# A change to a kernel

A Trainium2 kernel in raw Bass. Each change is traced through the code before it is run; then its result is given, and at the end why.

## The inputs

From the reference program:

~~~python
D_MODEL = 1024
BATCH = 1
SEQ = 512
DEPTH = 1
DEC_BATCH = 8
DEC_SEQ = 8
PAST_LEN = 2048
PAGE_SIZE = 128
NORM_EPS = 1e-6
SSM_D_INNER = 2 * D_MODEL
SSM_HEAD_DIM = 64
SSM_N_HEADS = SSM_D_INNER // SSM_HEAD_DIM
SSM_N_GROUPS = 8
SSM_D_STATE = 128
SSM_CONV_WIDTH = 4
SSM_CONV_DIM = SSM_D_INNER + 2 * SSM_N_GROUPS * SSM_D_STATE
SSM_BC_WIDTH = SSM_N_GROUPS * SSM_D_STATE
SSM_CHUNK = 128
ATTN_HEAD_DIM = 64
ATTN_N_HEADS = D_MODEL // ATTN_HEAD_DIM
ATTN_N_KV_HEADS = 4
ATTN_Q_PER_KV = ATTN_N_HEADS // ATTN_N_KV_HEADS
ATTN_Q_WIDTH = ATTN_N_HEADS * ATTN_HEAD_DIM
ATTN_KV_WIDTH = ATTN_N_KV_HEADS * ATTN_HEAD_DIM
WINDOW = 128
ROPE_THETA = 10000.0
PEER_N_KEYS = 128
PEER_N_EXPERTS = PEER_N_KEYS * PEER_N_KEYS
PEER_HEADS = 8
PEER_QUERY_DIM = 128
PEER_HALF_DIM = PEER_QUERY_DIM // 2
PEER_TOPK = 16
PEER_BLOCK = 128
IN_SPLIT_SIZES = (SSM_D_INNER, SSM_CONV_DIM, SSM_N_HEADS, ATTN_Q_WIDTH, ATTN_KV_WIDTH, ATTN_KV_WIDTH, D_MODEL, D_MODEL)
~~~

The reference program's inputs, by name, type and shape:

~~~text
x_prompt: float32 [1, 512, 1024]
x_sample: float32 [8, 8, 1024]
state_conv: float32 [1, 8, 3, 4096]
state_ssm: float32 [1, 8, 32, 64, 128]
cache_k_window: float32 [1, 8, 128, 4, 64]
cache_v_window: float32 [1, 8, 128, 4, 64]
norm_mix_w: float32 [1, 1024]
w_in: float32 [1, 1024, 9760]
conv_w: float32 [1, 4, 4096]
conv_b: float32 [1, 4096]
dt_bias: float32 [1, 32]
a_log: float32 [1, 32]
d_skip: float32 [1, 32]
ssm_norm_w: float32 [1, 2048]
w_ssm_out: float32 [1, 2048, 1024]
attn_sinks: float32 [1, 16]
w_attn_out: float32 [1, 1024, 1024]
w_out: float32 [1, 1024, 1024]
norm_ffn_w: float32 [1, 1024]
peer_w_q: float32 [1, 1024, 1024]
peer_sub_keys: float32 [1, 2, 128, 64]
peer_u: float32 [1, 16384, 1024]
peer_v: float32 [1, 16384, 1024]
norm_final_w: float32 [1024]
~~~

## The kernel

This version passes the check below. Parts that the changes do not touch are left out, as marked.

~~~python
from contextlib import ExitStack
import concourse.bass as bass
from concourse import mybir
import numpy as np
F32 = mybir.dt.float32
F32R = mybir.dt.float32r
BF16 = mybir.dt.bfloat16
U32 = mybir.dt.uint32
ALU = mybir.AluOpType
ACT = mybir.ActivationFunctionType
AX = mybir.AxisListType
P = 128
D = 1024
# ... lines 14 to 20 left out
NC = CHUNKS + 1
# ... lines 22 to 36 left out
SU = NC * NG
HALF_D = INNER // 2
WIN = 128
EXPERTS = 16384
ET = EXPERTS // P
# ... lines 42 to 48 stand in the diff
N_XBC = 1
N_GS = N_XBC + CX
N_Z = N_GS + GS_E
N_QKV = N_Z + CI
N_GT = N_QKV + 12
N_ATT = N_GT + GT_N
N_SSM = N_ATT + KD
N_SSL = N_SSM + 2 * GS_B
# ... lines 57 to 63 stand in the diff
TURNS = DT // (4 * QUADS)
BLOCKS = DT // TB
BTURNS = TURNS // BLOCKS
# ... lines 67 to 73 left out
N_LU = N_GU + BLOCKS * BLOCK_U
N_V = N_PQ + PH + ET
N_ALL = N_V + ET
U_ROUTE = 2 * PH - 2 + AHEAD_U
# ... lines 78 to 94 stand in the diff
P_SSL = P_SSM + GS_B
P_OUT = P_SSL + 2 * (KD - GS_B)
P_PQ = P_OUT + KD
P_SHIFT = N_PQ - P_PQ
# ... lines 99 to 101 left out
C_N = C_SEL + NB
# ... lines 103 to 105 left out
class Idx:
    def __init__(self, base, i=0, stride=0):
        self.b, self.i, self.s = base, i, stride
        self.par = base % 2
        if isinstance(i, int):
            base, i, stride = base + i * stride, 0, 0
        self.v = base + i * stride if stride else base
        self.half = base // 2 + i * (stride // 2) if stride else base // 2
        self.first = not stride and base < 2
        self.quart = ((self.v if isinstance(self.v, int) else self.b) - N_V) // 4 + i * (stride // 4)
def plus(n, k):
    return Idx(n.b + k, n.i, n.s)
# ... lines 118 to 124 stand in the diff
    def mark(self, ins):
        ins.then_inc(self.sem, 1)
        self.n += 1
# ... lines 128 to 131 left out
    def link(self, ins):
        self.mark(ins)
        self.wait()
    def enter(self, i, first, per):
        self.total, self.per = self.base + self.n, per
        self.base, self.n = i * per + (self.total - first * per), 0
    def leave(self, turns):
        assert self.n == self.per, (self.n, self.per)
        self.base, self.n = self.total + turns * self.per, 0
# ... lines 141 to 154 left out
def dram(t, i):
    if isinstance(i, int):
        return t[i]
    return t[bass.ds(i, 1)].rearrange("a p c -> (a p) c")
def dram3(t, i):
    if isinstance(i, int):
        return t[:, i]
    return t[:, bass.ds(i, 1)].rearrange("p a i t -> (p a) i t")
def build(nc, xT, wt, pu, pv, consts, params, fin_row, subk, conv_in, ropes, amask, smask, s_in, kct, kc, vc,
          yT, y_rows, conv_p, conv_s, ssm_p, ssm_s, kw_p, vw_p, kw_s, vw_s):
    g_dram = nc.dram_tensor("gates_dense", [P, BLOCKS, P, TB], F32).ap()
    acum_dram = nc.dram_tensor("decay_sums", [NC, NH, P], F32).ap()
    act_dram = nc.dram_tensor("activations", [ET, P, DT], F32).ap()
# ... lines 168 to 174 stand in the diff
        edge = [base]
        def region(nbytes):
            at_ = edge[0]
            edge[0] += (nbytes + 31) // 32 * 32
            assert edge[0] <= nc.sbuf_usable_end, edge[0]
            return [at_, at_ + nbytes]
        def put(reg, name, shape, dt=F32):
            size = 4 * int(np.prod(shape[1:]))
            t = nc.alloc_sbuf_tensor_at(name, shape, dt, offset=reg[0])
            reg[0] += (size + 31) // 32 * 32
            assert reg[0] <= reg[1], name
            return t
# ... lines 187 to 190 left out
            return r + [r[0]]
        raw_r, split_r = fixed(2 * 4096), fixed(4 * 4096)
        h_r = fixed(2 * 18432)
# ... lines 194 to 200 stand in the diff
        HL = put(h_r, "h_lo", [P, KD, T], F32R)
        X = put(x_r, "x", [P, KD, T])
        C = put(misc, "consts_sb", [P, C_N])
# ... lines 204 to 214 left out
        IDX = put(misc, "row_idx", [P, ROWS_N], U32)
        SG = put(misc, "row_gate", [P, ROWS_N])
        DOT = put(misc, "row_dot", [P, ROWS_N])
# ... lines 218 to 313 left out
        TIH = put(p_r, "top_idx_head", [P, NC, 2, TOPK], U32)
# ... lines 315 to 323 left out
        PCK = put(p_r, "pick", [P, PH, TOPK], U32)
# ... lines 325 to 328 left out
        EIJ = put(p_r, "expert_parts", [P, 3, PH * TOPK])
        SUM = put(p_r, "gate_sum", [P, 2, PH])
        g_r = over(r3)
        ACCS = put(over(r3), "row_acc", [P, D])
        HSB = nc.alloc_sbuf_tensor_at("h_rows_b", [P, D], F32, offset=r3[2] + 4 * D)
        ACCB = nc.alloc_sbuf_tensor_at("row_acc_b", [P, D], F32, offset=r3[2] + 4 * D)
        OJ = [put(g_r, f"onehot_j{i}", [P, 4, P]) for i in range(QUADS)]
        AI = [put(g_r, f"onehot_i{i}", [P, 4, P]) for i in range(QUADS)]
        HS = put(g_r, "h_rows", [P, D])
        GR = [put(g_r, f"row{i}", [P, D]) for i in range(4)]
        GR += [nc.alloc_sbuf_tensor_at(f"row{i}", [P, D], F32, offset=sk_at + 4096 * (i - 4))
               for i in range(4, RING)]
        gb_r = [over(r1)[0], r2[1]]
# ... lines 342 to 352 stand in the diff
        hu_r = over(r2)
        UH = put(hu_r, "weighted_hi", [P, KD, T], F32R)
        UL = put(hu_r, "weighted_lo", [P, KD, T], F32R)
        ACH = [put(e_r, f"act_hi{i}", [P, DT], F32R) for i in range(4)]
        ACL = [put(e_r, f"act_lo{i}", [P, DT], F32R) for i in range(4)]
        GE = [put(e_r, f"gelu{i}", [P, DT]) for i in range(4)]
        G4 = [put(e_r, f"g_tiles{i}", [P, BLOCKS, 4 * TB]) for i in range(2)]
# ... lines 360 to 376 left out
        def sem(name):
            return ctx.enter_context(nc.semaphore(name))
# ... lines 379 to 383 left out
        bcast_in = [sem(f"bcast_in{i}") for i in range(4)]
        acum_copied, rows_out, e2_in, e2_ready = [
# ... lines 386 to 392 stand in the diff
            sem(n) for n in ("row_used", "dots_done", "dot_gelu", "rows_done", "rows_turned")]
        sums_ready, added, sqf_ready, tok_std = [sem(n) for n in ("sums_ready", "added", "sqf_ready", "tok_std")]
        squares_summed, inv_spread, scaled, y_half = [
            sem(n) for n in ("squares_summed", "inv_spread", "scaled", "y_half")]
        act_out = [sem(f"act_out{i}") for i in range(2)]
        g_out = [sem(f"g_out{i}") for i in range(2)]
        raw_in = [sem(f"raw_in{i}") for i in range(2)]
        stored, ssm_stored = sem("stored"), sem("ssm_stored")
        hi_done, split_ready, tile_done = sem("hi_done"), sem("split_ready"), sem("tile_done")
# ... lines 402 to 412 left out
        cb_ready, act_own, e_ready, ec_ready, ce_ready, mt_ready = [
            sem(n) for n in ("cb_ready", "act_own", "e_ready", "ec_ready", "ce_ready", "mt_ready")]
# ... lines 415 to 434 left out
            sem(n) for n in ("score_ready", "score_copied", "head_done")]
        gmax, gexp, parts_ready, parts_turned, routed = [
# ... lines 437 to 443 stand in the diff
        def _(sp):
            def load(n, src):
                if not n.first:
                    sp.wait_ge(split_ready, n.v - 1)
                sp.dma_start(raw[n.par][:, :], src).then_inc(raw_in[n.par], 16)
# ... lines 449 to 451 left out
            for k in range(2):
                load(Idx(k), dram(wt, k))
            ahead = (N_GS + 3) // 2
# ... lines 455 to 537 left out
            for b in range(SB):
                rows = slice(b * SL, (b + 1) * SL)
                sp.dma_start(kw_s[b, WIN - SL:WIN, :], ktok[rows, 2 * P:4 * P]).then_inc(stored, 16)
                sp.dma_start(vw_s[b, WIN - SL:WIN, :], VK[rows, NC, :]).then_inc(stored, 16)
            load(Idx(N_GT + 4), dram(wt, N_GT + 4))
            with sp.Fori((N_GT + 5) // 2, N_V // 2) as i:
                for k in range(2):
# ... lines 545 to 565 stand in the diff
                if k == 2:
                    sp.wait_ge(y_half, 1)
                else:
# ... lines 569 to 571 left out
        def _(pool):
            def low(n):
                slot = slot_of(n)
# ... lines 575 to 577 left out
                pool.tensor_tensor(lo, raw[n.par][:, :], hi.bitcast(F32), ALU.subtract).then_inc(split_ready, 1)
            def rows(g):
# ... lines 580 to 583 left out
                else:
                    q = g - ROWS
                    (table, s), b = ((pu, ROWS + q) if q < B_DOTS else (pv, slot_at(q))), q % RING_V
                    pool.wait_ge(row_used, ROWS if q < RING_V else g + 1 - RING_V)
# ... lines 588 to 634 left out
            for g in range(NG):
                low(Idx(N_QKV + 4 + g))
                pool.wait_ge(zsq_ready, 2 * g + 2)
                pool.tensor_tensor(SQG[:, g, :], SQG[:, g, :], TMP[g % 2][:, :], ALU.add).then_inc(zsq_added, 1)
# ... lines 639 to 665 left out
            pool.dma_start(parts_dram[:, :, :, :].rearrange("t c l s -> t c (l s)"),
                           EIJ[DT - (CHUNKS - 1) * P:DN - (CHUNKS - 1) * P, :, :]).then_inc(b_moved, 16)
            for t in range(TURNS):
                for x in range(TURN_ROWS[t]):
                    rows(RING + sum(TURN_ROWS[:t]) + x)
                if t == 0:
                    pool.wait_ge(b_moved, 16)
                    for l in range(LANES):
                        pool.dma_start(EIB[l * NB:(l + 1) * NB, :, :], parts_dram[:, :, l, :]).then_inc(b_moved, 16)
# ... lines 675 to 683 left out
        def _(pe):
            def project(n, p, xh, xl, k0=0, first=True, last=True, l0=0, parts=None, landed=0, bank=None, turn=None, free=None):
                slot = slot_of(n)
                bank = 2 * p.par if bank is None else bank
                pe.wait_ge(split_ready, n.v + 1)
                if first and not p.first:
                    pe.wait_ge(slot_used[p.par], p.half if free is None else free)
                for k in range(KD):
                    if parts is not None:
                        pe.wait_ge(parts, landed + k + 1)
# ... lines 694 to 701 left out
                mm.then_inc(tile_done, 1)
            def project_pair(n, p):
                for j in range(2):
                    pe.wait_ge(split_ready, plus(n, j).v + 1)
                for k in range(KD):
                    pe.wait_ge(h_ready, KD + k + 1)
                    for j in range(2):
                        slot, par = slot_of(plus(n, j)), plus(p, j).par
# ... lines 710 to 714 left out
                        if k == KD - 1:
                            mm.then_inc(tile_done, 1)
# ... lines 717 to 844 left out
            def project_z(m, past=None, past_at=None, new=None, new_at=(), new_from=0, cb=None):
                n = Idx(N_Z + m)
                slot = slot_of(n)
# ... lines 848 to 886 left out
            def gate_raw(n, h, ps, sem):
                slot = slot_of(n)
# ... lines 889 to 922 left out
            slot = slot_of(n)
# ... lines 924 to 1055 left out
            slot = slot_of(n)
# ... lines 1057 to 1103 left out
            def single(n):
                p, slot = plus(n, -P_SHIFT), slot_of(n)
# ... lines 1106 to 1114 left out
            def single_pair(n):
# ... lines 1116 to 1119 left out
                for k in range(KD):
                    pe.wait_ge(h_ready, 3 * KD + k + 1)
                    for j in range(2):
                        slot, p = slot_of(plus(n, j)), plus(n, j - P_SHIFT)
# ... lines 1124 to 1126 left out
                        if k == KD - 1:
                            mm.then_inc(tile_done, 1)
# ... lines 1129 to 1170 left out
            def gates(t, quads, first=False):
                for k in quads:
                    pe.wait_ge(hot_ready, t * QUADS + (k + 1))
                    pe.wait_ge(hot_act, t * QUADS + (k + 1))
                    if not first:
                        pe.wait_ge(g_copied, t * QUADS + (k + 1 - QUADS))
# ... lines 1177 to 1201 left out
            pe.wait_ge(g_copied, TURNS * QUADS)
# ... lines 1203 to 1212 left out
            def down(n, v, first=False):
                s = slot_of(n)
                b = (n.b - N_V) % 4
                pe.wait_ge(split_ready, n.v + 1)
                pe.wait_ge(act_ready, v + 1)
# ... lines 1218 to 1225 left out
                mm.then_inc(tile_done, 1)
# ... lines 1227 to 1240 left out
            pe.wait_ge(split_ready, N_ALL)
            pe.wait_ge(act_ready, ET)
            pe.wait_ge(row_used, ROWS + B_ADDS + B_DOTS)
# ... lines 1244 to 1260 left out
        def _(act):
# ... lines 1262 to 1267 left out
            def weighted_high(w0, k):
                act.activation(UH[:, k, :], X[:, k, :], ACT.Copy, scale=Q[:, w0 + k:w0 + k + 1]).then_inc(hh_ready, 1)
# ... lines 1270 to 1275 left out
            def norm_high(turn):
                for k in range(KD):
                    act.wait_ge(hn_ready, turn * KD + k + 1)
                    act.activation(HH[:, k, :], TMP[k % 2][:, :], ACT.Copy).then_inc(hh_ready, 1)
# ... lines 1280 to 1282 left out
            def high(n, lag=2):
                slot = slot_of(n)
                if slot > 3:
                    lag = n.v + 1 - N_PQ if n.v > 3 else 0
                if lag:
                    act.wait_ge(tile_done, n.v - lag + 1)
# ... lines 1289 to 1295 stand in the diff
            touch()
            for k in range(KD):
                if k % 2 == 0:
# ... lines 1299 to 1324 left out
            def fill(n, m, k, first=False):
                if not first:
                    if not (isinstance(n.v, int) and n.v == N_XBC + 2):
                        high(plus(n, 2))
                    else:
                        act.wait_ge(tile_done, n.v + 1)
# ... lines 1331 to 1333 left out
                else:
                    act.wait_ge(tile_done, N_XBC + 2)
# ... lines 1336 to 1374 left out
            act.activation(ACT_[:, SEQ:T], PS[5][0:NH, 0:NS], ACT.Copy).then_inc(acum_copied, 1)
# ... lines 1376 to 1384 left out
            def take_early(t, h):
                act.wait_ge((ga_half, tile_done)[h], (t, N_GS + t)[h] + 1)
                act.activation(early_half(t, h), PS[2 - 2 * t + h][:, 0:HT], ACT.Copy).then_inc(ga_used, 1)
# ... lines 1388 to 1400 left out
            def exps(u):
# ... lines 1402 to 1411 left out
                ins.then_inc(act_own, 1)
                act.wait_ge(act_own, u + 1)
# ... lines 1414 to 1416 left out
            def take_b(j):
# ... lines 1418 to 1422 left out
                act.activation(BTK[0:L, 2 * q:2 * q + 2, :],
                               PS[0 if c == CHUNKS and q > 1 else 3][0:L, 0:2 * P].rearrange("p (g n) -> p g n", g=2),
                               ACT.Copy).then_inc(b_taken, 1)
            def z_tile(m):
                if m >= 2:
                    act.wait_ge(yz_ready, m - 1)
                for h in range(2):
                    act.wait_ge((z_half, tile_done)[h], (m, N_Z + m)[h] + 1)
                    act.activation(TMP[m % 2][:, h * HT:(h + 1) * HT], PS[2 + h][:, 0:HT], ACT.Silu)\
                        .then_inc(zs_ready, 1)
                    if m % 2 == 0 and h == (m == 0):
                        act.wait_ge(off_ready, m + 2)
                        act.activation(PAST[:, :], past_bank(m // 2)[:, :], ACT.Copy).then_inc(past_copied, 1)
# ... lines 1436 to 1570 left out
            def gate(n, p, buf, tiles, sem=None, value=None):
                high(plus(n, 2))
                if sem is not None:
                    act.wait_ge(sem, value)
                halves(TMP[buf], p, ACT.Sigmoid).then_inc(slot_used[p.par], 1)
                for k in range(1, tiles):
                    high(plus(n, 2 + k))
            def rinv_back(g, k):
                act.dma_start(RB[k][:, :], zinv_dram[g:g + 1, :].to_broadcast([P, T]) if isinstance(g, int) else
                              zinv_dram[bass.ds(g, 1), :].to_broadcast([P, T])).then_inc(bcast_in[k], 16)
# ... lines 1581 to 1587 left out
            def gate_back(m, k):
                act.dma_start(TMP[k][:, :], dram(ga_dram, m)).then_inc(ga_back[k], 16)
# ... lines 1590 to 1632 left out
            act.wait_ge(tile_done, N_OUT)
# ... lines 1634 to 1648 left out
            def queries(n, h, k):
                high(plus(n, 2))
                act.wait_ge(score_ready, h - 1)
                halves(QP[k], plus(n, -P_SHIFT), ACT.Copy).then_inc(slot_used[n.par], 1)
            def early(n, u, ahead=False):
                p, k = plus(n, -P_SHIFT), u.par
                if ahead:
                    act.wait_ge(tile_done, n.v + 1)
                else:
                    high(plus(n, 2))
                if not u.first:
                    act.wait_ge(act_out[k], u.half * 16)
                act.activation(TMP[k][:, 0:DT], PS[2 * p.par][:, 0:DT], ACT.Gelu).then_inc(slot_used[p.par], 1)
                act.wait_ge(slot_used[p.par], p.half + 1)
                act.dma_start(dram(act_dram, u.v), TMP[k][:, 0:DT]).then_inc(act_out[k], 16)
# ... lines 1664 to 1694 left out
            def gate_exp(r, L=P):
                for k in range(ROUTE_U):
                    if k == (ROUTE_U - 2 if isinstance(r, int) else ROUTE_U // 2):
                        act.wait_ge(gmax, r + 1)
                        act.activation(EIJ[0:L, 2, :], EIJ[0:L, 2, :], ACT.Exp).then_inc(gexp, 1)
# ... lines 1700 to 1703 left out
            act.activation(HS[:, D // 2:D], PS[5][:, :], ACT.Copy).then_inc(hs_done, 1)
# ... lines 1705 to 1707 left out
            def hots(t, k):
# ... lines 1709 to 1712 left out
                ins.then_inc(act_own, 1)
                act.wait_ge(act_own, t * QUADS + (SU + k + 1))
# ... lines 1715 to 1721 left out
            def gates_out(b, buf, q):
                part = slice(q * ET // 4, (q + 1) * ET // 4)
                act.wait_ge(g_copied, (b + 1) * (BTURNS * QUADS))
                act.dma_start(dram3(g_dram, b)[:, part, :], GB[buf][:, part, :]).then_inc(g_out[buf], 16)
            def g_block(b, buf, first, base, stride, i, before, last=False):
                if not first:
                    act.wait_ge(g_out[buf], (b - buf) * 32)
                for t in range(BTURNS):
                    for k in range(QUADS):
                        act.wait_ge(g_ready, b * (BTURNS * QUADS) + (QUADS * t + k + 1))
                        out = GB[buf][:, :, 16 * t + 4 * k:16 * t + 4 * k + 4]
                        act.activation(out, PS[4 + k][:, :].rearrange("p (i t) -> p i t", t=4), ACT.Copy)\
                            .then_inc(g_copied, 1)
                        if not last or t < BTURNS - 1:
# ... lines 1736 to 1743 stand in the diff
            with act.Fori(0, BLOCKS // 2 - 1) as i:
                g_block(i * 2 + 1, 1, False, BLOCK_U, 2 * BLOCK_U, i, i * 2)
# ... lines 1746 to 1756 stand in the diff
                    gates_out(BLOCKS - 1, (BLOCKS - 1) % 2, k)
                if k == 3:
                    act.wait_ge(rows_turned, 1)
                    act.activation(ACCS[:, 0:D // 2], PS[4][:, :], ACT.Copy)
# ... lines 1761 to 1803 stand in the diff
                        ahead(i, m, j)
            def weigh(k):
                act.activation(YO[:, k, :], X[:, k, 0:DN], ACT.Copy, scale=Q[:, Q_FIN + k:Q_FIN + k + 1])\
# ... lines 1807 to 1818 left out
            act.activation(ROW_STD, ROW_SUM, ACT.Sqrt, bias=Q[:, Q_EPS:Q_EPS + 1], scale=1.0 / D).then_inc(tok_std, 1)
# ... lines 1820 to 1829 left out
            act.activation(RINV[:, 0:DN], PS[5][:, 0:DN], ACT.Copy).then_inc(scaled, 1)
# ... lines 1831 to 1838 left out
        def _(dve):
# ... lines 1840 to 1847 left out
            def split(hi, lo, src):
                own.link(dve.tensor_copy(hi, src))
                return dve.tensor_tensor(lo, src, hi.bitcast(F32), ALU.subtract)
            def norm_h(turn, src, w0, scale_first):
# ... lines 1852 to 1854 left out
                for k in range(KD + 1):
# ... lines 1856 to 1860 left out
                    if k:
                        dve.wait_ge(hh_ready, done + k)
                        dve.tensor_tensor(HL[:, k - 1, :], TMP[(k - 1) % 2][:, :], HH[:, k - 1, :].bitcast(F32),
                                          ALU.subtract).then_inc(h_ready, 1)
                    if k in (1, (4, 2)[turn]):
                        scale_first(int(k > 1))
            def weighted_low(turn, w0, k):
                dve.wait_ge(hh_ready, k + (2 * turn * KD + 1))
                w = Q[:, w0 + k:w0 + k + 1] if isinstance(k, int) else Q[:, bass.ds(k + w0, 1)]
                dve.scalar_tensor_tensor(at(UL, k), at(X, k), w, at(UH, k).bitcast(F32),
                                         ALU.mult, ALU.subtract).then_inc(h_ready, 1)
            def add_square(turn, k):
# ... lines 1873 to 1876 left out
                dve.tensor_tensor(s[1], s[1], s[0], ALU.add).then_inc(sq_added, 1)
# ... lines 1878 to 1889 left out
            def scale_tile(j):
                dve.wait_ge(tile_done, j + 1)
# ... lines 1892 to 2260 left out
            def merge(n, p, m, k, sem, value):
                dve.wait_ge(tile_done, n.v + 1)
# ... lines 2263 to 2268 left out
                split(at(MH, m), at(ML, m), TMP[k][:, :]).then_inc(merged, 1)
# ... lines 2270 to 2282 left out
            def residual(i, k):
                n, p = Idx(N_OUT + k, i, 2), Idx(P_OUT + k, i, 2)
                dve.wait_ge(tile_done, n.v + 1)
                x = at(X, i * 2 + k)
                halves(p, x, x, ALU.add).then_inc(slot_used[p.par], 1)
# ... lines 2288 to 2304 left out
            def scale_query(j):
                n, p = Idx(N_PQ + j), Idx(P_PQ + j)
                dve.wait_ge(tile_done, n.v + 1)
                halves(p, QP[j], RINV, ALU.mult).then_inc(slot_used[p.par], 1)
            norm_h(1, X, Q_FFN, scale_query)
            def head(i, k):
# ... lines 2311 to 2313 left out
                for c in range(NC):
# ... lines 2315 to 2317 left out
                    idx = [TIH[0:L, c, j, :] for j in range(2)]
# ... lines 2319 to 2355 left out
            def route(c):
# ... lines 2357 to 2370 left out
                for h0 in range(0, PH, 2):
                    src = [CMB[0:L, h0 + j, :] for j in range(2)]
                    val = [BST[0:L, h0 + j, :] for j in range(2)]
                    idx = [PCK[0:L, h0 + j, :] for j in range(2)]
# ... lines 2375 to 2391 left out
                dve.tensor_tensor(gates, BST[0:L, :, :], BST[0:L, :, 0:1].to_broadcast([L, PH, TOPK]),
                                  ALU.subtract).then_inc(gmax, 1)
# ... lines 2394 to 2405 left out
                for s in range(2):
# ... lines 2407 to 2412 left out
                    own.link(dve.tensor_tensor(OHS[0:L, :, :, :], OHT[0:L, :, :, 0:TOPK // 2],
                                               OHT[0:L, :, :, TOPK // 2:TOPK], ALU.add))
                    own.link(dve.tensor_reduce(EIJ[0:L, s, :], OHS[0:L, :, :, :].rearrange(
                        "p h k a -> p (h k) a"), AX.X, ALU.add))
                dve.wait_ge(gexp, 1 if isinstance(c, int) and c == CHUNKS else c + 2)
# ... lines 2418 to 2428 stand in the diff
            sparse_rows()
            route(0).then_inc(parts_ready, 1)
            with dve.Fori(1, CHUNKS) as c:
                own.enter(c, 1, 65)
                route(c).then_inc(parts_ready, 1)
                own.leave(CHUNKS - 1)
            take_turned(CHUNKS - 1)
            dve.wait_ge(routed, CHUNKS)
            def one_hots(t, quads, first=False):
                for k in quads:
                    if not first:
                        dve.wait_ge(g_ready, t * QUADS + (k + 1 - QUADS))
# ... lines 2441 to 2449 left out
                    ins.then_inc(hot_ready, 1)
            def row_dot(s, b, landed, hs=HS):
                row = GR[b]
                dve.wait_ge(row_in[b], landed * 16 + 16)
                dve.scalar_tensor_tensor(row[:, :], row[:, :], 1.0, hs[:, :], ALU.mult, ALU.mult,
                                         accum_out=DOT[:, s:s + 1]).then_inc(row_used, 1)
            def low(n):
                slot = slot_of(n)
# ... lines 2458 to 2460 left out
                dve.tensor_tensor(lo, raw[slot][:, :], hi.bitcast(F32), ALU.subtract).then_inc(split_ready, 1)
# ... lines 2462 to 2471 left out
            for t in range(TURNS):
                if t == 1:
                    dve.wait_ge(split_ready, N_GU + 2)
                hot_turn(t, first=t == 0)
                if t == 5:
                    dve.wait_ge(b_moved, 16 * (LANES + 1))
                    own.mark(dve.tensor_tensor(
# ... lines 2479 to 2486 stand in the diff
                b = x % RING_V
                landed = len(range(b, ROWS, RING)) * 16 + 16
                landed = q // RING_V * 16 + landed if isinstance(q, int) else i * 32 + (x // RING_V * 16 - 16 + landed)
                if isinstance(q, int) and q < B_DOTS:
                    dve.wait_ge(row_in[b], landed)
                    dve.scalar_tensor_tensor(GR[b][:, :], GR[b][:, :], 1.0, HSB[:, :], ALU.mult, ALU.mult,
                                             accum_out=DOT[:, ROWS + q:ROWS + q + 1]).then_inc(row_used, 1)
                    return
                dve.wait_ge(row_in[b], landed)
                own.wait()
                if isinstance(q, int):
                    s, acc = slot_at(q), ACCB if B_ADDS <= q < B_ADDS + B_DOTS else ACCS
                    w = RW[:, s:s + 1]
                else:
                    w, acc = RW[:, bass.ds(q - 2 * B_DOTS, 1)], ACCS
                if first:
                    dve.tensor_scalar(acc[:, :], GR[b][:, :], w, None, ALU.mult).then_inc(row_used, 1)
                else:
# ... lines 2505 to 2517 stand in the diff
                    dve.wait_ge(split_ready, N_LU + 2)
                if j >= 2:
# ... lines 2520 to 2522 left out
            dve.wait_ge(row_used, ROWS)
            dve.nop(nofuse=True).then_inc(dots_done, 1)
# ... lines 2525 to 2532 stand in the diff
            dve.wait_ge(hs_done, 2)
            def down_steps(q, n_q):
                for q in range(q, q + n_q):
                    if q == B_ADDS:
# ... lines 2537 to 2560 stand in the diff
                dve.wait_ge(sums_ready, d + 1)
                dve.tensor_tensor(X[:, d, 0:DN], X[:, d, 0:DN], PS[d][:, 0:DN], ALU.add).then_inc(added, 1)
            def sum_squares(d):
                dve.wait_ge(sqf_ready, d + 1)
                own.wait()
                own.mark(dve.tensor_tensor(SQF[:, 0, 0:DN], SQF[:, 0, 0:DN], SQF[:, d, 0:DN], ALU.add))
# ... lines 2567 to 2587 left out
def kernel(x_prompt, x_sample, state_conv, state_ssm, cache_k_window, cache_v_window,
# ... lines 2589 to 2594 left out
    arr = {}
# ... lines 2596 to 2611 left out
    for m in range(KD):
        t += [tile(win, o_gs + m * P)] * (m >= GS_B) + [tile(ws[:D], m * P), tile(ws[D:], m * P)]
    t += tiles(wo, 0, KD)
    q = tiles(wpq, 0, PH)
    u = np.asarray(peer_u)[0].reshape(ET, P, KD, P).transpose(0, 3, 2, 1).reshape(ET, P, D)
    t += q[0:2]
    for h in range(PH):
        t += [u[2 * h:2 * h + 2]] + q[h + 2:h + 3]
# ... lines 2620 to 2626 stand in the diff
    c[:, C_TRI:C_TRI + P] = r[:, None] <= r
    s, same = np.arange(NS), np.arange(NS)[:, None] // SL == np.arange(NS) // SL
    c[:NS, C_BTRI:C_BTRI + NS] = (s[:, None] <= s) & same
# ... lines 2630 to 2633 left out
    c[:, C_SEL:C_SEL + NB] = r[:, None] % NB == np.arange(NB)
    arr["consts"] = c
# ... lines 2636 to 2680 left out
    for n in names:
        arr[n] = np.ascontiguousarray(arr[n])
        args.append(nc.dram_tensor(n, arr[n].shape, F32, kind="ExternalInput").ap())
    for n, shape in outs.items():
        args.append(nc.dram_tensor(n, shape, F32, kind="ExternalOutput").ap())
# ... lines 2686 to 2700 left out
~~~

## The check

Each version is built for the chip and then run in the instruction-level simulator with its race detector on. The run must end, and the outputs must be finite and agree with the reference within bounds. A version can fail by a data race, a semaphore race, a deadlock, NaN or inf, wrong values, a read of memory that it has not written, or a refusal by the build. The simulator fills memory that was never written with NaN and refuses most reads of bytes that still belong to an earlier tile. The race detector takes semaphore waits and drains, with what follows from them, as order. Queue order serves between TensorE's matmuls and transposes, except in the row-tile case below; on another engine it does not order a compute instruction's write after an earlier compute instruction's read, whatever the distance. It also counts as data races, when nothing orders them, two engines on one PSUM bank and 32-partition quadrant, reads included; two matmuls from different row tiles of one tiling mode into one bank and quadrant; and two Pool instructions in which different Q7 cores both read or both write the same 16 partitions, the cores being counted from each operand's start partition. A wait on an engine's compute instruction covers its earlier compute instructions. Most reads of SBUF or PSUM bytes last written under another tensor's name are refused, padding included.

## Change 1, to the kernel above

~~~diff
--- before.py
+++ after.py
@@ -42,7 +42,7 @@
 PH, TOPK = 8, 16
 STAIR = ((0, 2, 16), (2, 2, 8), (4, 4, 4), (8, 8, 2))
 CAND = sum(n * m for _, n, m in STAIR)
-TB = 48
+TB = 32
 EPS = 1e-6
 NEG = -1e30
 N_DT = 0
@@ -57,7 +57,7 @@
 N_OUT = N_SSL + 3 * (KD - GS_B)
 N_PQ = N_OUT + KD
 DN = 448
-NB = 16
+NB = 32
 LANES = P // NB
 DT = DN - NB
 QUADS = 4
@@ -78,17 +78,21 @@
 U_GU = U_ROUTE + NC * ROUTE_U
 U_LU = U_GU + BLOCKS * BLOCK_U
 LATE_U = ET - U_LU
+ACT_HOTS = SU + TURNS * QUADS
 SPARE = (2, 3, N_PQ + 2, N_PQ + 3)
 RING = 6
-RING_V = 5
+RING_V = 6
 ROWS = P
 ROWS_A = ROWS
 ROWS_N = ROWS + P // LANES
 TURN_ROWS = [4 - (t % 4 == 3 and t < 24) for t in range(TURNS)]
 ROWS_G = sum(TURN_ROWS)
 B_DOTS = P // LANES
-B_ADDS = 25
+B_ADDS = B_DOTS + 9
 STEPS = B_DOTS + ROWS_N
+QUAD_STEPS = STEPS // (ET // 4)
+AT_STEP = [0, 1, 3, 4, 6]
+FIRST_BODY = 7
 P_DT, P_XBC, P_QKV = N_DT, N_XBC, N_GS
 P_ATT = P_QKV + 12
 P_SSM = P_ATT + KD
@@ -118,7 +122,7 @@
 def slot_of(n):
     if isinstance(n.v, int) and n.v in SPARE:
         return 4 + n.v % 2
-    return n.b % 2 if n.b < N_V else (2, 3, 1, 0)[(n.b - N_V) % 4]
+    return n.b % 2 if n.b < N_V else (2, 3, 0, 1)[(n.b - N_V) % 4]
 class Chain:
     def __init__(self, eng, sem):
         self.eng, self.sem, self.base, self.n = eng, sem, 0, 0
@@ -168,7 +172,7 @@
     parts_dram = nc.dram_tensor("b_parts", [NB, 3, LANES, P // LANES], F32).ap()
     zinv_dram = nc.dram_tensor("group_roots", [NG, T], F32).ap()
     ga_dram = nc.dram_tensor("gates_raw", [GS_E + GT_N, P, T], F32).ap()
-    v_tiles = pv.rearrange("(i p) c -> i p c", p=P)
+    v_pairs = pv.rearrange("(m p a) c -> m p (a c)", p=P, a=2)
     ctx = ExitStack()
     with ctx:
         base = (nc.sbuf_base + 63) // 64 * 64
@@ -194,7 +198,8 @@
         x_r = fixed(18432)
         r1, r2, r3 = fixed(36864), fixed(36864), fixed(36864)
         misc = [edge[0], nc.sbuf_usable_end]
-        raw = [put(raw_r, f"raw{i}", [P, D]) for i in range(2)]
+        pairs = [put(raw_r, "raw_pair0", [P, 2 * D])]
+        raw = [pairs[0][:, i * D:(i + 1) * D] for i in range(2)]
         whi = [put(split_r, f"whi{i}", [P, KD, P], F32R) for i in range(2)]
         wlo = [put(split_r, f"wlo{i}", [P, KD, P], F32R) for i in range(2)]
         HH = put(h_r, "h_hi", [P, KD, T], F32R)
@@ -342,11 +347,12 @@
         GB = [put(gb_r, f"g_block{i}", [P, P, TB]) for i in range(2)]
         EJT = nc.alloc_sbuf_tensor_at("expert_turned", [P, 4, SEQ], F32, offset=r2[2] + 28672)
         HB = nc.alloc_sbuf_tensor_at("h_b", [P, KD, P], F32, offset=r2[2] + 20480)
-        EIB = nc.alloc_sbuf_tensor_at("expert_parts_b", [P, 3, P // LANES], F32, offset=r2[2] + 28672 - 256)
+        EIB = nc.alloc_sbuf_tensor_at("expert_parts_b", [P, 3, P // LANES], F32, offset=r2[2] + 28672 - 512)
         e_r = [over(r1)[0], r2[1]]
         whi += [put(e_r, f"whi{i}", [P, KD, P], F32R) for i in (2, 3)]
         wlo += [put(e_r, f"wlo{i}", [P, KD, P], F32R) for i in (2, 3)]
-        raw += [put(e_r, f"raw{i}", [P, D]) for i in (2, 3)]
+        pairs.append(put(e_r, "raw_pair1", [P, 2 * D]))
+        raw += [pairs[1][:, i * D:(i + 1) * D] for i in range(2)]
         k_r = [r3[2] + 12288, r3[1]]
         whi += [put(k_r, f"whi{i}", [P, KD, P], F32R) for i in (4, 5)]
         wlo += [put(k_r, f"wlo{i}", [P, KD, P], F32R) for i in (4, 5)]
@@ -386,7 +392,7 @@
             sem(n) for n in ("acum_copied", "rows_out", "e2_in", "e2_ready")]
         cache_in = [sem(f"cache_in{i}") for i in range(SB // 2)]
         gated_in = [sem(f"gated_in{i}") for i in range(4)]
-        v_in = [sem(f"v_in{i}") for i in range(4)]
+        v_in = [sem(f"v_in{i}") for i in range(2)]
         row_in = [sem(f"row_in{i}") for i in range(RING)]
         picks_ready, hs_ready, hs_done, b_moved = [sem(n) for n in ("picks_ready", "hs_ready", "hs_done", "b_moved")]
         row_used, dots_done, dot_gelu, rows_done, rows_turned = [
@@ -437,7 +443,7 @@
             sem(n) for n in ("gmax", "gexp", "parts_ready", "parts_turned", "routed")]
         hot_ready, g_ready, g_copied = sem("hot_ready"), sem("g_ready"), sem("g_copied")
         hot_act = sem("hot_act")
-        act_ready = sem("act_ready")
+        act_ready, act_gated = sem("act_ready"), sem("act_gated")
         y_done, rinv_ready = sem("y_done"), sem("rinv_ready")
         block = ctx.enter_context(nc.Block())
         @block.sync
@@ -545,21 +551,40 @@
                     n = Idx(k, i, 2)
                     load(n, dram(wt, n.v))
             load(Idx(N_V - 1), dram(wt, N_V - 1))
-            def load_v(n, v):
-                sp.dma_start(raw[slot_of(n)][:, :], dram(v_tiles, v)).then_inc(v_in[slot_of(n)], 16)
+            def load_v(b, m):
+                sp.dma_start(pairs[1 - b][:, :], dram(v_pairs, m)).then_inc(v_in[1 - b], 16)
+            def load_gates(k, v):
+                sp.dma_start(G4[k][:, :, :], g_dram[:, :, bass.ds(v, 4), :].rearrange("p b a t -> p b (a t)"))\
+                    .then_inc(gated_in[0], 16)
+            def load_act(j, v):
+                sp.dma_start(GE[j][:, :], dram(act_dram, v)).then_inc(gated_in[j], 16)
             sp.wait_ge(hot_ready, TURNS * QUADS)
             for b in range(2):
                 sp.wait_ge(g_out[b], 64 * ((BLOCKS + 1 - b) // 2))
-            for j in range(2):
-                load_v(Idx(N_V + j), j)
-            for j in range(2, 4):
-                sp.wait_ge(split_ready, N_V + j - 3)
-                load_v(Idx(N_V + j), j)
-            with sp.Fori(1, ET // 4) as i:
-                for j in range(4):
-                    n = Idx(N_V + j, i, 4)
-                    sp.wait_ge(split_ready, n.v - 3)
-                    load_v(n, i * 4 + j)
+            load_v(0, 0)
+            load_gates(0, 0)
+            for j in range(4):
+                load_act(j, j)
+            sp.wait_ge(split_ready, N_V)
+            load_v(1, 1)
+            for k in range(2):
+                sp.wait_ge(act_out[k], 16 * (ET // 2))
+            def load_next(i, v, k, j):
+                n = Idx(N_V + 4 * k + j, i, 8)
+                sp.wait_ge(act_ready, v - 3)
+                if j == 0:
+                    load_gates(k, v)
+                load_act(j, v)
+                sp.wait_ge(split_ready, n.v - 2)
+                load_v(j // 2, i * 4 + (2 * k + j // 2))
+                sp.wait_ge(act_ready, v - 2)
+                load_act(j + 1, v + 1)
+            for j in (0, 2):
+                load_next(0, 4 + j, 1, j)
+            with sp.Fori(1, ET // 8) as i:
+                for k in range(2):
+                    for j in (0, 2):
+                        load_next(i, i * 8 + (4 * k + j), k, j)
             sp.wait_ge(rows_done, 3)
             sp.dma_start(y_rows, YR[:, :]).then_inc(stored, 16)
             for k in (0, 3, 2, 6):
@@ -1289,7 +1314,7 @@
                 if n.b < N_V:
                     act.wait_ge(raw_in[n.par], n.half * 16 + 16)
                 else:
-                    act.wait_ge(v_in[slot], n.quart * 16 + 16)
+                    act.wait_ge(v_in[slot // 2], n.quart * 16 + 16)
                 act.activation(whi[slot][:, :, :].rearrange("p k c -> p (k c)"), raw[n.par if n.b < N_V else slot][:, :], ACT.Copy)\
                     .then_inc(hi_done, 1)
             act.wait_ge(setup, 1)
@@ -1736,8 +1761,9 @@
                             hots(b * BTURNS + (t + 1), k)
                         if k % 2 == 0:
                             continue
-                        if before is not None and t < 2:
-                            gates_out(before, 1 - buf, 2 * t + k // 2)
+                        if before is not None and t == 0:
+                            for q in (k - 1, k):
+                                gates_out(before, 1 - buf, q)
                         x = base + 2 * t + k // 2
                         early(Idx(N_GU + x, i, stride), Idx(U_GU + x, i, stride))
             g_block(0, 0, True, 0, 0, 0, None)
@@ -1746,11 +1772,9 @@
                 g_block(i * 2 + 2, 0, False, 2 * BLOCK_U, 2 * BLOCK_U, i, i * 2 + 1)
             for b in (BLOCKS - 2, BLOCKS - 1):
                 g_block(b, b % 2, False, b * BLOCK_U, 0, 0, b - 1, last=b == BLOCKS - 1)
-            def load_gates(k, v):
-                act.dma_start(G4[k][:, :, :], g_dram[:, :, bass.ds(v, 4), :].rearrange("p b a t -> p b (a t)"))\
-                    .then_inc(gated_in[0], 16)
-            def load_act(j, v):
-                act.dma_start(GE[j][:, :], dram(act_dram, v)).then_inc(gated_in[j], 16)
+            def act_hi(j, v):
+                act.wait_ge(act_gated, v + 1)
+                act.activation(ACH[j][:, :], GE[j][:, :], ACT.Copy).then_inc(act_own, 1)
             for k in range(LATE_U - 6):
                 early(Idx(N_LU + k), Idx(U_LU + k))
                 if k < 4:
@@ -1761,43 +1785,31 @@
                     act.activation(ACCS[:, D // 2:D], PS[5][:, :], ACT.Copy)
                     act.activation(HSB[:, 0:D // 2], PS[6][:, :], ACT.Copy)
                     act.activation(HSB[:, D // 2:D], PS[7][:, :], ACT.Copy).then_inc(hs_done, 1)
-            for b in range(2):
-                act.wait_ge(g_out[b], 64 * ((BLOCKS + 1 - b) // 2))
-            act.wait_ge(hot_ready, TURNS * QUADS)
             for j in range(4):
                 k = LATE_U - 6 + j
                 early(Idx(N_LU + k), Idx(U_LU + k))
-                if j == 0:
-                    load_gates(0, 0)
-                load_act(j, j)
             for k in range(2):
                 early(Idx(N_V - 2 + k), Idx(ET - 2 + k))
             act.wait_ge(dots_done, 1)
             act.activation(DGE[:, 0:ROWS], DOT[:, 0:ROWS], ACT.Gelu).then_inc(dot_gelu, 1)
-            for j in range(2, 4):
+            for j in range(4):
+                if j > 1:
+                    high(Idx(N_V + j), lag=j + 1)
+                act_hi(j, j)
+            for j in range(4, 8):
                 high(Idx(N_V + j), lag=4)
-            for k in range(2):
-                act.wait_ge(act_out[k], 16 * (ET // 2))
-            for j in range(4):
-                act.wait_ge(act_ready, j + 1)
-                if j == 0:
-                    load_gates(1, 4)
-                load_act(j, j + 4)
-                high(Idx(N_V + 4 + j), lag=4)
+                act_hi(j - 4, j)
             act.dma_start(FIN[:, :], fin_row.to_broadcast([P, D])).then_inc(small_in, 16)
             def ahead(i, m, j):
-                act.wait_ge(act_ready, i * 8 + (4 + 4 * m + j + 1))
-                if j == 0:
-                    load_gates(m, i * 8 + (8 + 4 * m))
-                load_act(j, i * 8 + (8 + 4 * m + j))
                 high(Idx(N_V + 8 + 4 * m + j, i, 8), lag=4)
+                act_hi(j, i * 8 + (8 + 4 * m + j))
             for i in range(3):
                 for m in range(2):
                     for j in range(4):
-                        ahead(i, m, j)
-                        if (i, m, j) == (2, 0, 0):
+                        if (i, m, j) == (2, 1, 0):
                             act.wait_ge(row_used, ROWS + B_DOTS)
                             act.activation(DGE[:, ROWS:ROWS_N], DOT[:, ROWS:ROWS_N], ACT.Gelu).then_inc(dot_gelu, 1)
+                        ahead(i, m, j)
             with act.Fori(3, ET // 8 - 1) as i:
                 for m in range(2):
                     for j in range(4):
@@ -2418,11 +2430,18 @@
                 own.link(dve.tensor_reduce(SUM[0:L, 0, :], gates, AX.X, ALU.add))
                 own.link(dve.reciprocal(SUM[0:L, 1, :], SUM[0:L, 0, :]))
                 return dve.tensor_tensor(gates, gates, bc(SUM[0:L, 1, :], TOPK), ALU.mult)
+            def row_index(at_, parts):
+                idx, tmp = IDX[:, at_], DOT[:, at_]
+                own.link(dve.tensor_copy(idx, parts[:, 0, :]))
+                own.link(dve.tensor_scalar(idx, idx, 1, None, ALU.bitwise_and))
+                own.link(dve.tensor_copy(tmp, idx))
+                own.link(dve.scalar_tensor_tensor(tmp, tmp, 0.5 - P // 2, parts[:, 1, :], ALU.mult, ALU.add))
+                own.link(dve.scalar_tensor_tensor(tmp, parts[:, 0, :], float(P // 2), tmp, ALU.mult, ALU.add))
+                own.mark(dve.tensor_scalar(idx, tmp, 2.0, None, ALU.mult))
             def sparse_rows():
                 own.mark(dve.tensor_copy(STEP[:, :], iota[:, 0:TOPK]))
                 own.link(route(CHUNKS))
-                own.mark(dve.scalar_tensor_tensor(IDX[:, 0:ROWS], EIJ[:, 0, :], float(P), EIJ[:, 1, :],
-                                                  ALU.mult, ALU.add))
+                row_index(slice(0, ROWS), EIJ)
                 dve.tensor_copy(SG[:, 0:ROWS], EIJ[:, 2, :]).then_inc(picks_ready, 1)
                 own.wait()
                 dve.wait_ge(picks_ready, 1)
@@ -2479,8 +2498,7 @@
                         HB[:, :, :].rearrange("p k (l t) -> p k l t", l=LANES),
                         HH[:, :, DT:DN].bitcast(F32).unsqueeze(2).to_broadcast([P, KD, LANES, NB]),
                         HL[:, :, DT:DN].bitcast(F32).unsqueeze(2).to_broadcast([P, KD, LANES, NB]), ALU.add))
-                    own.mark(dve.scalar_tensor_tensor(IDX[:, ROWS:ROWS_N], EIB[:, 0, :], float(P), EIB[:, 1, :],
-                                                      ALU.mult, ALU.add))
+                    row_index(slice(ROWS, ROWS_N), EIB)
                     own.wait()
                     dve.tensor_copy(SG[:, ROWS:ROWS_N], EIB[:, 2, :]).then_inc(picks_ready, 1)
             def row_step(q, x, i=0, first=False):
@@ -2505,13 +2523,14 @@
                     dve.scalar_tensor_tensor(acc[:, :], GR[b][:, :], w, acc[:, :],
                                              ALU.mult, ALU.add).then_inc(row_used, 1)
                 dve.wait_ge(row_used, q + (ROWS + 1))
-            def acts(b, k, n, first=False):
+            def gated(b, k, n):
                 dve.wait_ge(gated_in[b], n.quart * 32 + 32 if b == 0 else n.quart * 16 + 16)
                 ge = GE[b][:, :].rearrange("p (b t) -> p b t", b=BLOCKS)
-                own.link(dve.tensor_tensor(ge, ge, G4[k][:, :, b * TB:(b + 1) * TB], ALU.mult))
-                if not first:
-                    dve.wait_ge(tile_done, n.v - 3)
-                split(ACH[b][:, :], ACL[b][:, :], GE[b][:, :]).then_inc(act_ready, 1)
+                dve.tensor_tensor(ge, ge, G4[k][:, :, b * TB:(b + 1) * TB], ALU.mult).then_inc(act_gated, 1)
+            def act_low(b, n):
+                dve.wait_ge(act_own, n.v + (ACT_HOTS + 1 - N_V))
+                dve.tensor_tensor(ACL[b][:, :], GE[b][:, :], ACH[b][:, :].bitcast(F32), ALU.subtract)\
+                    .then_inc(act_ready, 1)
             late = ROWS - ROWS_G
             for j in range(LATE_U):
                 if j == 2:
@@ -2525,8 +2544,9 @@
             for b in range(2):
                 dve.wait_ge(g_out[b], 64 * ((BLOCKS + 1 - b) // 2))
             for j in range(4):
+                gated(j, 0, Idx(N_V + j))
                 low(Idx(N_V + j))
-                acts(j, 0, Idx(N_V + j), first=True)
+                act_low(j, Idx(N_V + j))
             dve.wait_ge(dot_gelu, 1)
             dve.wait_ge(dots_done, 1)
             own.link(dve.tensor_tensor(RW[:, 0:ROWS], DGE[:, 0:ROWS], SG[:, 0:ROWS], ALU.mult))
@@ -2537,24 +2557,24 @@
                         dve.wait_ge(dot_gelu, 2)
                         own.link(dve.tensor_tensor(RW[:, ROWS:ROWS_N], DGE[:, ROWS:ROWS_N], SG[:, ROWS:ROWS_N], ALU.mult))
                     row_step(q, q, first=q == B_ADDS)
-            for v in range(1, 10):
+            for v in range(1, 2 * FIRST_BODY):
                 for j in range(4):
                     n = Idx(N_V + 4 * v + j)
+                    gated(j, v % 2, n)
                     low(n)
-                    acts(j, v % 2, n)
-                    down_steps(5 * (v - 1) + j, 1 + j // 3)
-            with dve.Fori(5, ET // 8) as i:
-                own.enter(i, 5, 16)
+                    act_low(j, n)
+                    down_steps(QUAD_STEPS * (v - 1) + AT_STEP[j], AT_STEP[j + 1] - AT_STEP[j])
+            with dve.Fori(FIRST_BODY, ET // 8) as i:
                 for m in range(2):
                     for j in range(4):
                         n = Idx(N_V + 4 * m + j, i, 8)
+                        gated(j, m, n)
                         low(n)
-                        acts(j, m, n)
-                        for x in range(j, j + 1 + j // 3):
-                            x = 5 * m + x
-                            row_step(i * 10 + (x - 5), x, i)
-                own.leave(ET // 8 - 5)
-            down_steps(STEPS - 5, 5)
+                        act_low(j, n)
+                        for x in range(AT_STEP[j], AT_STEP[j + 1]):
+                            x = QUAD_STEPS * m + x
+                            row_step(i * (2 * QUAD_STEPS) + (x - QUAD_STEPS), x, i)
+            down_steps(STEPS - QUAD_STEPS, QUAD_STEPS)
             own.wait()
             dve.nop(nofuse=True).then_inc(rows_done, 1)
             def add_dense(d):
@@ -2620,7 +2640,8 @@
     t += [u[2 * PH:]]
     arr["wt"] = np.concatenate(t, 0)
     assert len(arr["wt"]) == N_V
-    arr["pu"], arr["pv"] = np.asarray(peer_u)[0], np.asarray(peer_v)[0]
+    arr["pu"], arr["pv"] = [np.asarray(w)[0].reshape(ET // 2, 2, P, D).transpose(0, 2, 1, 3).reshape(EXPERTS, D)
+                            for w in (peer_u, peer_v)]
     c = np.zeros((P, C_N), f)
     r = np.arange(P)
     c[:, C_ID:C_ID + P] = r[:, None] == r
~~~

### Trace

1. Hunks in order.
- `TB` 48→32, `NB` 16→32: `LANES`, `DT`, `TURNS`, `BLOCKS`, `B_DOTS` follow.
- New `ACT_HOTS`, `QUAD_STEPS`, `AT_STEP`, `FIRST_BODY`; `RING_V` 6; `B_ADDS = B_DOTS + 9`.
- `slot_of`: V order (2,3,0,1).
- `v_pairs`; `raw` becomes views of `raw_pair0`, `raw_pair1`; `EIB` offset −512; `v_in` two semaphores; new `act_gated`.
- SP: `load_v` in pairs; `load_gates`, `load_act` move from ACT (`G4`, `GE`, `gated_in`, `g_dram`, `act_dram`).
- ACT: `v_in[slot // 2]`; `gates_out` all at t == 0; new `act_hi` (`ACH`, `act_own`); `g_out`, `hot_ready`, `act_out`, `act_ready` waits removed; lags; Gelu moved to (2,1,0).
- DVE: `row_index`; `acts` split into `gated`, `act_low`; step schedule; `own.enter/leave` removed.
- Host: `pu`, `pv` permuted.

2. Constants. `LANES` = 4, `DT` = 416, `TURNS` = 26, `BLOCKS` = 13, `BTURNS` = 2, `B_DOTS` = 32, `ROWS_N` = 160, `STEPS` = 192, `QUAD_STEPS` = 6, `B_ADDS` = 41. Before: `BLOCKS` = 9, `BTURNS` = 3, both block counts odd. `ROWS_G` = 104 − 6 = 98 (before 102), so `late` = 30. `BLOCK_U` and the use of `late` are left out.

3. Blocks. `g_block` covers 0, then `Fori(0, 5)` blocks 1..10, then 11, 12: thirteen. `g_out[0]` ends at 7·64 = 448 = `64 * ((BLOCKS + 1 - b) // 2)`; `g_out[1]` at 384. The four `gates_out` parts now issue at t = 0, k = 1, 3, so each block still adds 64. `x = base + 2 * t + k // 2` spans 4 per block.

4. Space. `GB` shrinks to 16384 bytes each. `EIB` is 3·32·4 = 384 bytes at 28160..28544 of r2, below `EJT` (28672); `HB` spans 20480..24576. `raw_pair0` is 8192 bytes, all of `raw_r`. `G4` is 13·128·4 = 6656 against 6912. `IDX`, `SG`, `DOT` grow by 64 bytes each; the `misc` total cannot be formed.

5. Do the first SP gate loads read `act_dram` before it is written? The writer is `early`: `act.dma_start(dram(act_dram, u.v), TMP[k]...).then_inc(act_out[k], 16)`. SP issues `load_act(j, j)` for j = 0..3 after waiting only `hot_ready` ≥ 104 and `g_out` ≥ 448/384. The `g_out` increments come from DMAs issued on ACT's queue, the last ones inside the `LATE_U - 6` loop. Each later `early` waits `act_out[k]` ≥ `u.half * 16` on ACT, so tiles 0..3 have landed before ACT issues those `gates_out`. The chain act_out wait → ACT issue → `g_out` → SP wait orders the read. From tile 4 on, `sp.wait_ge(act_out[k], 16 * (ET // 2))` covers everything.

6. Do those loads overwrite live bytes? `GE`, `G4`, `raw_pair1` lie in `e_r`, over r1..r2, shared with `GB`, `EJT`, `HB`, `EIB`. Offsets: `whi`/`wlo` 2,3 take 16384, `raw_pair1` 16384..24576, `ACH`/`ACL` 8·1664 to 37888, `GE` to 44544, `G4` to 57856 (r2 offset 20992). `HB` starts at r2+20480, so `G4[1]` overlaps its first 512 bytes; before, the end was 8·1728 + 4·1728 + 2·6912 + 24576 = 59136, also overlapping. `G4[1]` is first loaded after `act_ready` ≥ 1; the PE read of `HB` is left out, and `rows_turned` is waited by ACT before `act_hi(0, 0)`, which precedes `act_ready` 1. `GB` (0..32768) is released by the `g_out` waits. `UH`/`UL` lie over r2 too; their last use is left out. The old ACT loads carried the same two waits that SP holds.

7. `raw_pair0` reload. `load_v(1, 1)` writes raw[0], raw[1] after `split_ready` ≥ `N_V`, meaning `low` of tiles up to `N_V − 1` is done. In `load_next`, j = 0, k = 1, i = 0: n = `N_V`+4, wait `split_ready` ≥ `N_V`+2 covers `low` of `N_V`, `N_V`+1, the readers of `pairs[1]`; `low` reads `hi`, which ACT wrote from the same raw. j = 2: wait `N_V`+4 covers slots 0, 1. Pair index `i * 4 + 2k + j // 2` equals v/2. Last trip i = 15, k = 1, j = 2: pair 63, in bounds.

8. `v_in` counts. Slots 2,3 map to `v_in[1]`, incremented by `load_v(0, ·)`; slots 0,1 to `v_in[0]`. One load per quad each, waited at `quart * 16 + 16`. The next load is issued only after both tiles' `low`, hence after both ACT waits. `high` for `N_V`, `N_V`+1 comes from `early(N_V - 2 + k)` via `plus(n, 2)`.

9. `gated_in`. `gated_in[0]` receives two DMAs per quad, waited at the full 32; next quad's loads wait `act_ready` ≥ v − 3, after the DVE wait. `GE[j]` reload for v waits `act_low(v − 4)`, which followed `act_hi(v − 4)` through `act_own`. `G4[k]` was last read by `gated` of tiles v−8..v−5, earlier on DVE than `act_low(v − 4)`, whose increment SP waits.

10. `ACH`/`ACL` overwrite against PE. `act_hi(j-4, j)` follows `high(..., lag=4)`, waiting `tile_done` ≥ n.v − 3, i.e. `down(v − 4)` done. `act_low` inherits it through `act_own`. First quad: `high(N_V+2, lag=3)` waits `tile_done` ≥ `N_V`, so the tiles up to `N_V − 1` (parity slots 0 and 1) are finished; lag 4 for `N_V`+3 gives the same value. `ACH[1..3]` bytes overlap `GB[1]` up to 32768; `act_gated` follows DVE's `g_out` wait.

11. `act_own` base. `hots` waits `t * QUADS + SU + k + 1`, final `SU + 104` = `ACT_HOTS`; `act_low` waits `ACT_HOTS + v + 1`. DVE now waits on a semaphore only ACT increments in order. `act_low` reads `GE` written by `gated` on DVE, ordered via `act_gated` → `act_hi` → `act_own`.

12. Deadlock? DVE: gated(v), low(v) needs high(v); act_low(v) needs act_hi(v). ACT: high(v) needs `down(v − 4)`. The second Gelu waits `row_used` ≥ 160 before tile 8+16+4 = 28; step q = 31 runs in quad v = 6 (steps 30..35), `AT_STEP` j = 1, tile 25. DVE reaches it without tile 28. `dot_gelu` ≥ 2 is needed at q = 41, quad 7, j = 3, tile 31, after ACT's Gelu. `dots_done` precedes DVE's first `gated`.

13. Row steps. Static quads 1..13 cover q = 0..77; the loop starts at 7·12 − 6 = 78, ends 15·12 + 5 = 185; the tail covers 186..191. `ACCB` steps 41..72 are static. In the loop b = x % 6 = q % 6. Landed: q = 78 needs `q // 6` = 13 → 208; formula `i * 32 + x // 6 * 16 - 16` = 224 − 16 = 208; x = 6 gives 224 for q = 84. `RW` index q − 64 runs 14..121; `slot_at` is left out. No `own.mark` remains in the loop, so dropping `enter` is consistent.

14. Permutation. New row m·256 + 2p + a holds expert (2m+a)·128 + p. `row_index`: 2·(64·i + j + (0.5 − 64)·a) = 128·i + 2j + a − 128a = 256m + 2j + a, exact in fp32. `v_pairs` half a is tile 2m+a. `DOT` as scratch is linked before `own.wait()`, ahead of the dots. The `bitwise_and` acts on uint32 in and out; the Trainium skill's DVE operand page states AND is exact in raw-bit mode with a raw immediate.

15. Weighing. No printed line yields a fault: counts, indices and waits close. The riskiest new access is SP's early `load_act(j, j)`, closed by the `g_out` waits through ACT's `act_out` waits. Remaining exposure lies in left-out constants and `slot_at`. The version is forecast to pass.

Verdict before the run: it passes the check (chance of passing: 66 in 100).

### Result

The version passed the check. It also gave the right result on a Trainium2 chip.

## Why change 1 passed

A near version read memory that it had not written, or went out of bounds:

~~~text
RuntimeError: Attempt to read data for sbuf tensor raw2_225 (id: 182) accessed memory that's potentially conflicting with
  - raw_pair1_224 (line 354, 
~~~

From that version to this one:

~~~diff
--- before.py
+++ after.py
@@ -199,6 +199,6 @@
         r1, r2, r3 = fixed(36864), fixed(36864), fixed(36864)
         misc = [edge[0], nc.sbuf_usable_end]
-        raw = [put(raw_r, f"raw{i}", [P, D]) for i in range(2)]
-        pairs = [nc.alloc_sbuf_tensor_at("raw_pair0", [P, 2 * D], F32, offset=raw_r[2])]
+        pairs = [put(raw_r, "raw_pair0", [P, 2 * D])]
+        raw = [pairs[0][:, i * D:(i + 1) * D] for i in range(2)]
         whi = [put(split_r, f"whi{i}", [P, KD, P], F32R) for i in range(2)]
         wlo = [put(split_r, f"wlo{i}", [P, KD, P], F32R) for i in range(2)]
@@ -352,6 +352,6 @@
         whi += [put(e_r, f"whi{i}", [P, KD, P], F32R) for i in (2, 3)]
         wlo += [put(e_r, f"wlo{i}", [P, KD, P], F32R) for i in (2, 3)]
-        pairs.append(nc.alloc_sbuf_tensor_at("raw_pair1", [P, 2 * D], F32, offset=e_r[0]))
-        raw += [put(e_r, f"raw{i}", [P, D]) for i in (2, 3)]
+        pairs.append(put(e_r, "raw_pair1", [P, 2 * D]))
+        raw += [pairs[1][:, i * D:(i + 1) * D] for i in range(2)]
         k_r = [r3[2] + 12288, r3[1]]
         whi += [put(k_r, f"whi{i}", [P, KD, P], F32R) for i in (4, 5)]
~~~

The change makes `load_v` fill two weight tiles with one DMA into `pairs[1 - b]`, while `high` and `low` still read `raw[slot]`. The deciding rule is the check's own: most reads of SBUF or PSUM bytes last written under another tensor's name are refused.

`raw += [pairs[1][:, i * D:(i + 1) * D] for i in range(2)]` keeps this right. Slots 2 and 3 are column views of `raw_pair1`, so writer and readers share one name. `raw_pair0` does the same for slots 0 and 1.

The near version allocated `raw_pair1` at `offset=e_r[0]` without advancing the region, then put `raw2` and `raw3` on the same 8192 bytes. `load_v(0, 0)` wrote them as `raw_pair1`. Tile `N_V` maps to slot 2, so its read went through `raw2`, and the message names exactly `raw2_225` against `raw_pair1_224`. The reader is likely ACT's `high`, which runs before `low`; the message names no instruction. `raw0` and `raw1` over `raw_pair0` were aliased the same way, but that refusal was not run. The addresses were the same in both versions, so this is a naming rule; the near version on a chip was not run.

Reuse of a pair is ordered by `sp.wait_ge(split_ready, n.v - 2)`: `N_V + 2` covers `low` of both earlier tiles, and `v_in[slot // 2]` orders the reads.

The trace in hindsight. The counts of steps 3, 7 and 13 recompute correctly (448/384, pair 63, 78..185, 208/224). Step 1 noted that `raw` becomes views, but no step tested the writer's name against the reader's, the point where the near version failed; step 15 ranked `load_act(j, j)` riskiest instead.

Step 10 is incomplete in "`ACH[1..3]` bytes overlap `GB[1]`": all four `ACH` (24576..31232) lie in `GB[1]` (16384..32768), and `ACL[0]` (31232..32896) overlaps its end. The `g_out` wait it cites covers them all.

Steps 2, 6 and 13 rested on left-out lines (`BLOCK_U`, the use of `late`, the last reads of `HB`, `UH`, `UL`, and `slot_at`). The pass settles those doubts and the legality of `bitwise_and` on `IDX`.

To carry over. When a change merges several loads into one DMA with a wider destination, check that each existing reader reads a view of that destination tensor, not a second tensor allocated on the same bytes, and that the reload waits for the last reader of every part.
